# A change to a kernel

A Trainium2 kernel in Tile. Each change is traced through the code before it is run; then its result is given, and at the end why.

## The reference

~~~python
import math
import jax, jax.numpy as jnp
from jax import lax
import numpy as np
D_MODEL = 1024
BATCH = 1
SEQ = 2048
DEPTH = 1
HEAD_DIM = 64
N_Q_HEADS = 8
N_KV_HEADS = 2
GQ = N_Q_HEADS // N_KV_HEADS
WINDOW = 128
BLOCK = 128
ROPE_THETA = 10000.0
D_A = N_Q_HEADS * HEAD_DIM
D_KV = N_KV_HEADS * HEAD_DIM
CHUNK = 128
N_GROUPS = 4
D_B = D_MODEL // 2
GROUP_W = D_B // N_GROUPS
EPS = 1e-6
NEG = -1e30
SPLIT_SIZES = [D_A, D_KV, D_KV, D_A,
               D_B, D_B, D_B,
               2 * D_MODEL]
SPLIT_IDX = [int(s) for s in np.cumsum(SPLIT_SIZES)[:-1]]
D_IN = int(sum(SPLIT_SIZES))
kernel_name = "hybrid_swa_sink_gmlp_gated_block"
def _rms(x, g):
    xf = x.astype(jnp.float32)
    y = xf * lax.rsqrt(jnp.mean(xf * xf, axis=-1, keepdims=True) + EPS)
    return (y * g.astype(jnp.float32)).astype(x.dtype)
def _layernorm(x, g, b):
    xf = x.astype(jnp.float32)
    mu = jnp.mean(xf, axis=-1, keepdims=True)
    var = jnp.mean(jnp.square(xf - mu), axis=-1, keepdims=True)
    y = (xf - mu) * lax.rsqrt(var + EPS)
    return (y * g.astype(jnp.float32) + b.astype(jnp.float32)).astype(x.dtype)
def _rope(t, positions):
    half = HEAD_DIM // 2
    inv_freq = ROPE_THETA ** (-jnp.arange(half, dtype=jnp.float32) / half)
    ang = positions.astype(jnp.float32)[..., None] * inv_freq
    cos = jnp.cos(ang)[:, :, None, :]
    sin = jnp.sin(ang)[:, :, None, :]
    tf = t.astype(jnp.float32)
    t1, t2 = tf[..., :half], tf[..., half:]
    out = jnp.concatenate([t1 * cos - t2 * sin, t2 * cos + t1 * sin], axis=-1)
    return out.astype(t.dtype)
def _band(t):
    b, s, h, d = t.shape
    tb = t.reshape(b, s // BLOCK, BLOCK, h, d)
    prev = jnp.pad(tb[:, :-1], ((0, 0), (1, 0), (0, 0), (0, 0), (0, 0)))
    return jnp.concatenate([prev, tb], axis=2)
def _swa_with_sinks(q, k, v, sinks):
    b, s = q.shape[:2]
    nb = s // BLOCK
    qb = q.reshape(b, nb, BLOCK, N_KV_HEADS, GQ, HEAD_DIM)
    kb, vb = _band(k), _band(v)
    scores = jnp.einsum('bnqkgd,bnjkd->bnkgqj', qb, kb).astype(jnp.float32)
    scores = scores * (1.0 / math.sqrt(HEAD_DIM))
    qi = jnp.arange(BLOCK)[:, None]
    kj = jnp.arange(2 * BLOCK)[None, :]
    rel = qi + BLOCK - kj
    in_win = (rel >= 0) & (rel < WINDOW)
    blk = jnp.arange(nb)[:, None, None]
    valid = in_win[None] & ((blk > 0) | (kj[None] >= BLOCK))
    scores = jnp.where(valid[None, :, None, None], scores, NEG)
    sink = sinks.astype(jnp.float32).reshape(N_KV_HEADS, GQ)[None, None, :, :, None, None]
    sink = jnp.broadcast_to(sink, scores.shape[:-1] + (1,))
    probs = jax.nn.softmax(jnp.concatenate([scores, sink], axis=-1), axis=-1)[..., :-1]
    out = jnp.einsum('bnkgqj,bnjkd->bnqkgd', probs.astype(v.dtype), vb)
    return out.reshape(b, s, N_Q_HEADS * HEAD_DIM)
def _chunked_spatial_gating(u, v, ln_g, ln_b, w_s, b_s):
    b, s, _ = v.shape
    nc = s // CHUNK
    vn = _layernorm(v, ln_g, ln_b).reshape(b, nc, CHUNK, N_GROUPS, GROUP_W)
    causal = jnp.tril(jnp.ones((CHUNK, CHUNK), dtype=bool))
    w = jnp.where(causal[None], w_s, jnp.zeros((), w_s.dtype))
    sv = jnp.einsum('gts,bnsgc->bntgc', w, vn) + b_s.T[None, None, :, :, None]
    return u * sv.reshape(b, s, D_B)
def setup_inputs(seed: int = 0) -> dict:
    key = jax.random.key(seed)
    ks = jax.random.split(key, 18)
    f32 = jnp.float32
    nrm = lambda k, shape, s: jax.random.normal(k, shape, f32) * s
    x = jax.random.normal(ks[0], (BATCH, SEQ, D_MODEL), f32)
    c = jax.random.normal(ks[1], (BATCH, D_MODEL), f32)
    positions = jnp.broadcast_to(jnp.arange(SEQ, dtype=jnp.int32), (BATCH, SEQ))
    return {
        "x": x,
        "c": c,
        "positions": positions,
        "w_ada": nrm(ks[2], (DEPTH, D_MODEL, 3 * D_MODEL), 0.5 * D_MODEL ** -0.5),
        "b_ada": nrm(ks[3], (DEPTH, 3 * D_MODEL), 0.02),
        "g_pre": 1.0 + nrm(ks[4], (DEPTH, D_MODEL), 0.05),
        "g_post": 1.0 + nrm(ks[5], (DEPTH, D_MODEL), 0.05),
        "w_in": nrm(ks[6], (DEPTH, D_MODEL, D_IN), D_MODEL ** -0.5),
        "sinks": nrm(ks[7], (DEPTH, N_Q_HEADS), 1.0),
        "ln_v_g": 1.0 + nrm(ks[8], (DEPTH, D_B), 0.05),
        "ln_v_b": nrm(ks[9], (DEPTH, D_B), 0.02),
        "w_s": nrm(ks[10], (DEPTH, N_GROUPS, CHUNK, CHUNK), CHUNK ** -0.5),
        "b_s": 1.0 + nrm(ks[11], (DEPTH, N_GROUPS, CHUNK), 0.1),
        "w_proj_a": nrm(ks[12], (DEPTH, D_A, D_MODEL), D_A ** -0.5),
        "w_proj_b": nrm(ks[13], (DEPTH, D_B, D_MODEL), D_B ** -0.5),
        "w_out": nrm(ks[14], (DEPTH, D_MODEL, D_MODEL), D_MODEL ** -0.5),
    }
def reference(x, c, positions, w_ada, b_ada, g_pre, g_post, w_in, sinks,
              ln_v_g, ln_v_b, w_s, b_s, w_proj_a, w_proj_b, w_out):
    b, s, _ = x.shape
    c_act = jax.nn.silu(c)
    for l in range(DEPTH):
        ada = (c_act @ w_ada[l] + b_ada[l])[:, None, :]
        shift, scale, gate = jnp.split(ada, 3, axis=-1)
        h = _rms(x, g_pre[l]) * (1.0 + scale) + shift
        proj = h @ w_in[l]
        q, k, v, z_a, u_b, v_b, z_b, g_logits = jnp.split(proj, SPLIT_IDX, axis=-1)
        q = _rope(q.reshape(b, s, N_Q_HEADS, HEAD_DIM), positions)
        k = _rope(k.reshape(b, s, N_KV_HEADS, HEAD_DIM), positions)
        v = v.reshape(b, s, N_KV_HEADS, HEAD_DIM)
        y_a = _swa_with_sinks(q, k, v, sinks[l]) * jax.nn.silu(z_a)
        y_b = _chunked_spatial_gating(jax.nn.gelu(u_b, approximate=False),
                                      jax.nn.gelu(v_b, approximate=False),
                                      ln_v_g[l], ln_v_b[l], w_s[l], b_s[l])
        y_b = y_b * jax.nn.silu(z_b)
        gates = jax.nn.sigmoid(g_logits)
        gate_a, gate_b = jnp.split(gates, 2, axis=-1)
        merged = gate_a * (y_a @ w_proj_a[l]) + gate_b * (y_b @ w_proj_b[l])
        y = merged @ w_out[l]
        x = x + gate * _rms(y, g_post[l])
    return x
_drawn_inputs = setup_inputs
def setup_inputs(seed=0):
    import zlib
    import numpy as np
    out = dict(_drawn_inputs(seed))
    spreads = {}
    factors = {'g_post': 3.502, 'sinks': 37.504, 'ln_v_g': 8.0, 'ln_v_b': 35.317, 'b_s': 2.746}
    for name, (base, spread) in spreads.items():
        noise = np.random.default_rng([zlib.crc32(name.encode()), seed]).standard_normal(out[name].shape)
        drawn = base * np.exp(spread * noise) if base else spread * noise
        out[name] = __import__('jax').numpy.asarray(drawn.astype(out[name].dtype))
    for name, factor in factors.items():
        out[name] = (out[name] * factor).astype(out[name].dtype)
    return out
~~~

## The kernel

This version passes the check below. Parts that the changes do not touch are left out, as marked.

~~~python
import math
from contextlib import ExitStack
import concourse.bass as bass
import concourse.tile as tile
from concourse import mybir
from concourse._compat import with_exitstack
F32 = mybir.dt.float32
F32R = mybir.dt.float32r
I32 = mybir.dt.int32
AF = mybir.ActivationFunctionType
ALU = mybir.AluOpType
AX = mybir.AxisListType
P = 128
D = 1024
KT = D // P
# ... lines 16 to 20 left out
NB = SEQ // P
NEG = -1e30
EPS = 1e-6
SM = 0.125
MAGIC = 12582912.0
NPAIR = 19
LA = 3
C_C, C_BSH, C_BSC, C_GPRE, C_LNG, C_LNB, C_INV, C_SGN = 0, 8, 16, 24, 32, 36, 40, 41
NCOL = 42
def _pieces(v, bits):
    hi = round(v * 2.0**bits) / 2.0**bits
    return hi, v - hi
TWO_PI = 2.0 * math.pi
D1 = math.remainder(2.0**22, TWO_PI)
D0 = math.remainder(2.0**12, TWO_PI)
D1A, D1B = _pieces(D1, 11)
D0A, D0B = _pieces(D0, 11)
P1, P2 = _pieces(TWO_PI, 11)
BANK = ("X", "W", "Y", "X", "Y", "Z", "Y")
FRESH = (True, True, False, False, False, False, False)
NFIRST = 3
NLAST = 2
@with_exitstack
def hybrid_block(ctx: ExitStack, tc: tile.TileContext, xt, x, wada, wgate, wI, wP, wO,
                 colc, rowc, bs, sinks, ws, pos, consts, mcp, out):
    nc = tc.nc
    act, dve, pool, pe, sp = nc.scalar, nc.vector, nc.gpsimd, nc.tensor, nc.sync
    cp = ctx.enter_context(tc.tile_pool(name="cp", bufs=1))
    wp = ctx.enter_context(tc.tile_pool(name="wp", bufs=1))
    sb = ctx.enter_context(tc.tile_pool(name="sb", bufs=1))
    mp = ctx.enter_context(tc.tile_pool(name="mp", bufs=3))
    pX = ctx.enter_context(tc.tile_pool(name="pX", bufs=1, space=bass.MemoryType.PSUM))
    pb = ctx.enter_context(tc.tile_pool(name="pb", bufs=2, space=bass.MemoryType.PSUM))
    pS = ctx.enter_context(tc.tile_pool(name="pS", bufs=1, space=bass.MemoryType.PSUM))
    uid = [0]
# ... lines 56 to 62 stand in the diff
        t = wp.tile([P, 2 * 512], F32R, tag="W", name=nm("W"), bufs=BUFS["W"])
        return t.rearrange("p (a b) -> p a b", a=2)
    def T_new(dt=F32R):
        return sb.tile([P, 8 * 512], dt, tag="T", name=nm("T"), bufs=BUFS["T"])
    def flat(tag, dt=F32):
        return t2(tag, [P, 512], dt)
    def const(shape, name, dt=F32):
        return cp.tile(shape, dt, tag=name, name=name)
    def small(n, tag):
        return mp.tile([P, n], F32, tag=tag, name=nm(tag))
    def bank():
        return pb.tile([P, 512], F32, tag="b", name=nm("b"))
    def dram(name, shape):
        return tc.dram_tile(shape, F32, name=name)
    sS = [[dram(f"sS{n}_{i}", [P, 512]) for i in range(4)] for n in range(NPAIR)]
    hT = [[dram(f"hT{p}_{kt}", [P, 512]) for kt in range(4)] for p in range(7)]
    oT = {p: [dram(f"oT{p}_{kt}", [P, 512]) for kt in range(4)] for p in (1, 2, 4, 6)}
    g_s = [[dram(f"g{f}_{i}", [P, TG]) for i in range(4)] for f in range(16)]
    za_s = [dram(f"za{i}", [P, 4, TG]) for i in range(4)]
    ya_s = [dram(f"ya{i}", [P, 4, TG]) for i in range(4)]
    yb_s = [dram(f"yb{i}", [P, 4, TG]) for i in range(4)]
    m_s = [dram(f"m{i}", [P, KT, TG]) for i in range(4)]
    vb_s = [dram(f"vb{i}", [P, 4, TG]) for i in range(4)]
    vn_s = [dram(f"vn{s}", [P, 8, 512]) for s in range(NS)]
    q_s = [dram(f"q{s}", [P, 2, 4, NT]) for s in range(NS)]
    k_s = dram("k_s", [P, 2, P + SEQ])
    v_s = dram("v_s", [P, NB + 1, P])
    cs_s = [dram(f"cs{i}", [P, TG]) for i in range(2)]
    rs_s = dram("rs_s", [1, NT])
    col = const([P, 48], "col")[:, 0:NCOL]
    sp.dma_start(col, colc)
    ones = const([P, P], "ones")
    dve.memset(ones, 1.0)
    wide = ones[:, None, :].broadcast_to([P, 4, P])
    nhalf = const([P, 16], "nhalf")[:, 0:8]
# ... lines 98 to 100 left out
    ident, mC = cst[:, 0:P], cst[:, P : 2 * P]
    mcpt = const([P, P], "mcpt", I32)
    snk8 = const([P, 16], "snk8")[:, 0:8]
    AS = const([P, 2 * KT], "AS")
    A, SH = AS[:, 0:KT], AS[:, KT : 2 * KT]
    wT = const([P, 4, P], "wT")
    Tt = const([P, 4, P], "Tt")
    BK = {b: pX.tile([P, 512], F32, tag=b, name=f"bank{b}") for b in "XYZW"}
    def pow_rstd(dst, src, scale, eps=EPS):
        n = src.shape[1]
        v = small(n, "pw")
        pool.tensor_scalar(out=v, in0=src, scalar1=scale, scalar2=eps, op0=ALU.mult, op1=ALU.add)
        pool.tensor_tensor(out=dst, in0=v, in1=nhalf[:, :n], op=ALU.pow)
    def sub(o, a, b):
        dve.tensor_tensor(out=o, in0=a, in1=b, op=ALU.subtract)
    def psub(o, a, b, op=ALU.subtract):
        pool.tensor_tensor(out=o, in0=a, in1=b, op=op)
    def add(o, a, b):
        dve.tensor_tensor(out=o, in0=a, in1=b, op=ALU.add)
    def split(src, hi, lo):
        act.copy(hi, src)
        sub(lo, src, hi.bitcast(F32))
    def mm3(o, w, t, kts, start, stop):
        last = kts[-1]
        for kt in kts:
            sl = slice(kt * P, (kt + 1) * P)
            for n, (i, j) in enumerate(((0, 0), (0, 1), (1, 0))):
                pe.matmul(o, w[:, i, sl], t[:, j, kt, :], start=start and kt == kts[0] and n == 0,
                          stop=stop and kt == last and n == 2, skip_group_check=True)
# ... lines 130 to 139 left out
    def want(n):
        while cur["prep"] < min(n + 1, len(preps)):
            k = cur["prep"]
            fetch_to(k + 4)
            low_now()
            ready.append(w_of(preps[k]()))
            while cur["sum"] < min(k + 2, len(sums)):
                for f in sums[cur["sum"]]:
                    f()
                cur["sum"] += 1
            fetch_to(k + 5)
            cur["prep"] += 1
    def w_get():
        n = taken[0]
        taken[0] += 1
        want(n + LA)
        if n + LA >= len(preps):
            low_now()
        w = ready[n]
        ready[n] = None
        return w
    def w_of(src):
        w = w_new()
        act.copy(w[:, 0, :], src)
        due.append(lambda: sub(w[:, 1, :], src, w[:, 0, :].bitcast(F32)))
        return w
    hooks, slot = {}, [0]
    def later(n, f, post=False):
        hooks.setdefault((slot[0] + n, post), []).append(f)
    def do_hooks(post):
        for f in hooks.pop((slot[0], post), ()):
            f()
    def step(body):
        do_hooks(False)
        body()
        do_hooks(True)
        slot[0] += 1
    def fetch(env, key, src, tag="raw"):
        def f():
            r = flat(tag) if tag != "P" else t2("P", [P, 528])[:, 0:512]
            sp.dma_start(r if len(src.shape) == 2 else r.rearrange("p (a b) -> p a b", a=src.shape[1]), src)
            env[key] = r
        return f
    def combos(env, n, first):
# ... lines 184 to 196 stand in the diff
        def s4():
            low_now()
            second(env["A12"], env["A12"], env["A11"])
            keep(3, env["A12"])
        sums.extend([[], [s13, s2], [], [], [s4], [], []] if first else [[s13], [], [s2], [], [s4], [], []])
        preps.extend([lambda k=k: env[k] for k in ("A11", "S1", "A11", "A12", "A21", "A12", "A22")])
    def stream_fresh(quads, n=None):
        env, at = {}, len(preps)
        first = n is not None and n < NFIRST
        plan = [(0, "A11", "raw"), (1, "A21", "raw"), (1, "A22", ("P", "P", "S")[n] if first else "raw"),
                (3, "A12", "S" if first else "raw")]
        if first:
            plan.append((6, "A22", "raw"))
        for off, key, tag in plan:
            loads.append((at + off, fetch(env, key, quads[key], tag)))
        combos(env, n, first)
    def stream_stored(quads, n):
        env, at = {}, len(preps)
        srcs = (quads["A11"], sS[n][0], sS[n][1], quads["A12"], sS[n][2], sS[n][3], quads["A22"])
        for off, src in enumerate(srcs):
            loads.append((at + off, fetch(env, off, src)))
            preps.append(lambda off=off: env[off])
            sums.append([])
    def wI_quads(n):
        return {k: wI[n, i] for i, k in enumerate(("A11", "A12", "A21", "A22"))}
    def m_quads(s, i):
        a, b = m_s[2 * s], m_s[2 * s + 1]
        ts = slice(i * P, (i + 1) * P)
        return {"A11": a[:, 0:4, ts], "A12": a[:, 4:8, ts], "A21": b[:, 0:4, ts], "A22": b[:, 4:8, ts]}
    def by_product(m):
        lo = len(preps) - 7 * m
        for z in (preps, sums):
            z[lo:] = [z[lo + 7 * i + p] for p in range(7) for i in range(m)]
        mine = [(lo + ((k - lo) % 7) * m + (k - lo) // 7, f) for k, f in loads if k >= lo]
        loads[:] = [z for z in loads if z[0] < lo] + sorted(mine, key=lambda z: z[0])
    def presum(n):
        env, q = {}, wI_quads(n)
        for key in ("A11", "A21", "A22", "A12"):
            fetch(env, key, q[key], "x")()
        def s13():
            env["S1"] = flat("S")
            psub(env["S1"], env["A21"], env["A22"], ALU.add)
            psub(env["A21"], env["A11"], env["A21"])
            store(2, sS[n][0], env["S1"])
            store(2, sS[n][2], env["A21"])
        def s2():
            psub(env["A11"], env["S1"], env["A11"])
            store(2, sS[n][1], env["A11"])
        def s4():
            psub(env["A12"], env["A12"], env["A11"])
            store(2, sS[n][3], env["A12"])
# ... lines 248 to 250 left out
    for n in range(NPAIR - NLAST):
        stream_fresh(wI_quads(n), n)
        if n == NFIRST - 1:
            by_product(NFIRST)
# ... lines 255 to 260 left out
    for s in range(NS):
        for j in range(KT):
            for ab in range(2):
                env, at = {}, len(preps)
                loads.append((at, fetch(env, 0, wP[j, ab])))
                preps.append(lambda env=env: env[0])
# ... lines 267 to 272 left out
    def t_load(T, p, n, srcs):
        rs = []
        for src in srcs:
            rs.append(flat("x"))
            sp.dma_start(rs[-1], src)
        def high(k0):
            if k0 == 0:
                T[p] = t_new()
            for kt in (k0, k0 + 1):
                act.copy(T[p][:, 0, kt, :], rs[kt])
        def low(k0):
            for kt in (k0, k0 + 1):
                sub(T[p][:, 1, kt, :], rs[kt], T[p][:, 0, kt, :].bitcast(F32))
# ... lines 286 to 288 left out
    class Block:
        def __init__(self, banks, evac, tag="e"):
            self.b, self.evac, self.tag = banks, evac, tag
        def run(self, p, w, T):
            b = self.b
            mm3(b[BANK[p]], w, T[p], range(2), FRESH[p], False)
            do_hooks("mid")
            mm3(b[BANK[p]], w, T[p], range(2, 4), False, True)
            if p == 0:
                if b["W"] is not b["Y"]:
                    self.copy("Y", "X")
            elif p == 1:
                self.wsb = flat(self.tag)
                act.copy(self.wsb, b["W"])
                if b["W"] is b["Y"]:
                    self.copy("Y", "X")
            elif p == 2:
                if b["Z"] is not b["X"]:
                    self.copy("Z", "Y")
            elif p == 3:
                self.evac("11", b["X"], True)
                if b["Z"] is b["X"]:
                    self.copy("Z", "Y")
            elif p == 4:
                c = flat("e")
                add(c, b["Y"], self.wsb)
                self.evac("22", c, False)
            elif p == 5:
                add(self.wsb, b["Z"], self.wsb)
# ... lines 318 to 320 left out
        def copy(self, to, of):
            act.copy(self.b[to], self.b[of])
    def two_banks(x, y):
        return {"X": x, "Z": x, "Y": y, "W": y}
    ET = mybir.EngineType
    ctx.enter_context(tc.manual_schedule(engines={ET.PE, ET.Pool, ET.Activation, ET.DVE, ET.SP}))
    th = small(KT, "ss")
    cact = const([P, 16], "cact")[:, 0:KT]
    act.activation(out=th, in_=col[:, C_C : C_C + KT], func=AF.Tanh, scale=0.5)
    dve.scalar_tensor_tensor(out=cact, in0=th, scalar=1.0, in1=col[:, C_C : C_C + KT], op0=ALU.add, op1=ALU.mult)
    dve.tensor_scalar(out=cact, in0=cact, scalar1=0.5, scalar2=None, op0=ALU.mult)
    def warm(n):
        for _ in range(n):
            pe.matmul(BK["X"], ones, wide, start=True, stop=True, skip_group_check=True)
# ... lines 335 to 337 left out
    xh = [[None, None] for _ in range(KT)]
    for kt in range(4):
        xh[kt][1] = flat("q") if kt < 3 else ropew[:, 6, :]
        xh[kt][0] = (rg[:, 0:512], rg[:, 512:1024], wT.rearrange("p a b -> p (a b)"), Tt.rearrange("p a b -> p (a b)"))[kt]
    for kt in range(4):
        xh[4 + kt][1] = flat("x")
    for kt in range(4):
        xh[4 + kt][0] = flat("x")
    def x_load(h):
        for kt in range(KT):
            sp.dma_start(xh[kt][h], xt[0, kt][:, h * 512 : (h + 1) * 512])
    def ada_load(hf):
        for kk in range(KT):
            sp.dma_start(adaw[hf][kk // 4][:, kk % 4, :], wada[hf, kk])
    posi = ropew[:, 7, :].bitcast(I32)
    for g in range(NG):
        pool.dma_start(posi[32 * g : 32 * (g + 1), :], pos[g : g + 1, :].broadcast_to([32, TG]))
# ... lines 355 to 358 left out
    def rope_steps():
        a, n1, r, n0, s = (ropew[:, i, :] for i in range(5))
        def tsc(o, i, s1, op0, s2=None, op1=None):
            if op1 is None:
                dve.tensor_scalar(out=o, in0=i, scalar1=s1, scalar2=None, op0=op0)
            else:
                dve.tensor_scalar(out=o, in0=i, scalar1=s1, scalar2=s2, op0=op0, op1=op1)
        def stt(o, i, sc, i1):
            dve.scalar_tensor_tensor(out=o, in0=i, scalar=sc, in1=i1, op0=ALU.mult, op1=ALU.add)
        dve.tensor_copy(a, posi)
        yield
        tsc(a, a, col[:, C_INV : C_INV + 1], ALU.mult)
        yield
        tsc(n1, a, 2.0**-22, ALU.mult, MAGIC, ALU.add)
        yield
        tsc(n1, n1, -MAGIC, ALU.add)
# ... lines 375 to 377 left out
        tsc(n0, r, 2.0**-12, ALU.mult, MAGIC, ALU.add)
        yield
        tsc(n0, n0, -MAGIC, ALU.add)
# ... lines 381 to 383 left out
        tsc(a, r, MAGIC * 2.0**-11, ALU.add)
        yield
        tsc(a, a, -MAGIC * 2.0**-11, ALU.add)
# ... lines 387 to 397 left out
        dve.tensor_tensor(out=a, in0=s, in1=r, op=ALU.add)
        yield
        tsc(a, a, 1.0 / TWO_PI, ALU.mult, MAGIC, ALU.add)
        yield
        tsc(a, a, -MAGIC, ALU.add)
# ... lines 403 to 407 left out
        dve.tensor_tensor(out=r, in0=s, in1=r, op=ALU.add)
# ... lines 409 to 417 left out
        tsc(a, a, -1.0, ALU.mult, math.pi / 2, ALU.add)
        yield
        act.activation(out=a, in_=a, func=AF.Sin)
        sp.dma_start(cs_s[0], a)
    rope_it = rope_steps()
    def rope_do(n):
        for _ in range(n):
            next(rope_it, None)
    sq, rbs, rs0 = [None, None], [None, None], [None, None]
    def squares(h, kts):
        for kt in kts:
            if kt == 0:
                sq[h] = flat("e")
                act.activation(out=sq[h], in_=xh[kt][h], func=AF.Square)
            else:
                t = flat("m")
                act.activation(out=t, in_=xh[kt][h], func=AF.Square)
                add(sq[h], sq[h], t)
    def rstd(h, b):
        for i in range(4):
            pe.matmul(b[:, 2 * i : 2 * i + 2], sq[h][:, i * P : (i + 1) * P], ones[:, 0:2],
                      start=True, stop=True, skip_group_check=True)
        ss = small(4, "ss")
        dve.tensor_copy(ss, b[:, 0:8].rearrange("p (t two) -> p t two", two=2)[:, :, 0])
        rs0[h] = small(4, "rs")
        pow_rstd(rs0[h], ss, 1.0 / D)
    def rstd_out(h, b):
        for i in range(4):
            pe.matmul(b[:, i * P : (i + 1) * P], rs0[h][:, i : i + 1].broadcast_to([P, P]), ident,
                      start=True, stop=True, skip_group_check=True)
        rbs[h] = flat("e")
        act.copy(rbs[h], b)
    def xn(kt, h):
        dve.tensor_tensor(out=xh[kt][h], in0=xh[kt][h], in1=rbs[h], op=ALU.mult)
# ... lines 452 to 481 stand in the diff
        c1 = slice(kt, kt + 1)
        act.activation(out=xh[kt][h], in_=xh[kt][h], func=AF.Identity, scale=A[:, c1], bias=SH[:, c1])
    T = [None] * 7
    def t_src(p, kt):
        return (xh[kt][0], xh[kt][0], xh[kt][0], xh[kt + 4][0], xh[kt][1], xh[kt + 4][1], xh[kt + 4][0])[p]
    def t_y(p, kt):
        if p < 4:
            h_raw(kt + 4 * (p > 1), (0, 1, 1, 0)[p])
    def t_d(p, kt):
        if p in (1, 2, 4, 6):
            a = (None, xh[kt][1], xh[kt + 4][1], None, xh[kt + 4][1], None, xh[kt + 4][0])[p]
            b = xh[kt][1] if p == 4 else xh[kt][0]
            sub(t_src(p, kt), a, b)
    def t_hi(p, kt):
        if kt == 0 and T[p] is None:
            T[p] = t_new()
        act.copy(T[p][:, 0, kt, :], t_src(p, kt))
    def t_lo(p, kt):
        sub(T[p][:, 1, kt, :], t_src(p, kt), T[p][:, 0, kt, :].bitcast(F32))
    def t_part(p, i):
        if i < 4:
            t_y(p, i)
        if 1 <= i < 5:
            t_d(p, i - 1)
            t_hi(p, i - 1)
# ... lines 507 to 536 stand in the diff
            g = 2 * s + h
            for i, key in enumerate("cs"):
                t = flat("m")
                for r in range(4):
                    at = 64 * (r // 2) + r % 2
                    sp.dma_start(t[at : at + 64 : 2, :] if at < 64 else t[at:P:2, :], cs_s[i][32 * g : 32 * (g + 1), :])
                if key == "s":
                    later(3, lambda t=t: act.activation(out=t, in_=t, func=AF.Copy, scale=col[:, C_SGN : C_SGN + 1]))
                ropet[key, h] = t
    def setup_sgu():
        sp.dma_start(wT, ws)
        sp.dma_start(Tt.rearrange("p g t -> p (g t)"), bs.broadcast_to([P, 512]))
        def mask():
            pool.affine_select(out=wT, in_=wT, pattern=[[0, 4], [1, P]], compare_op=ALU.is_ge, fill=0.0,
                               base=0, channel_multiplier=-1)
        def go():
            rw = bank()
            pe.matmul(rw, ones, wT.rearrange("p g t -> p (g t)"), start=True, stop=True)
            later(1, lambda: fin(rw))
        def fin(rw):
            for g in range(4):
                dve.scalar_tensor_tensor(out=Tt[:, g, :], in0=rw[:, g * P : (g + 1) * P],
                                         scalar=col[:, C_LNB + g : C_LNB + g + 1], in1=Tt[:, g, :],
                                         op0=ALU.mult, op1=ALU.add)
        later(3, mask)
        later(5, go, True)
    def zero_heads():
        z = flat("S")
        pool.memset(z, 0.0)
        sp.dma_start(k_s[:, :, 0:P], z[:, 0 : 2 * P].rearrange("p (a b) -> p a b", a=2))
        sp.dma_start(v_s[:, 0, :], z[:, 0:P])
    def half(key):
        return int(key[1]) - 1
    def ft(key):
        return int(key[0]) - 1
    def store(n, dst, t):
        later(n, lambda: sp.dma_start(dst, t))
    def ev_vb(s, c0):
        def ev(key, src, psum):
            t = flat("e") if psum else src
# ... lines 577 to 579 left out
    def ln_step(s, i):
# ... lines 581 to 583 left out
        def turn():
            st["b"] = bank()
            for c in range(4):
                pe.transpose(st["b"][:, c * P : (c + 1) * P], t[:, c, :], ident)
# ... lines 588 to 593 left out
        def norm():
            mv, rv = st["mv"]
            vn = flat("q")
# ... lines 597 to 601 left out
    def rope_finish(h, R, put_out, wait):
        st = {}
        def turn():
            st["hi"] = flat("x", F32R)
# ... lines 606 to 608 left out
        def mix():
            psub(st["rot"], st["rot"], ropet["s", h], ALU.mult)
            dve.tensor_tensor(out=R, in0=R, in1=ropet["c", h], op=ALU.mult)
        def both():
            add(R, R, st["rot"])
            act.copy(st["hi"], R)
        def low():
            sub(R, R, st["rot"])
# ... lines 617 to 621 left out
    def rope_in(src, psum, tag):
        if not psum:
            return src
        R = flat(tag)
        act.copy(R, src)
        return R
    def ev_kv(s):
        def ev(key, src, psum):
# ... lines 630 to 636 left out
            else:
                t = src
                if psum:
                    t = flat("e")
                    act.copy(t, src)
                def turn():
                    b = bank()
                    for c in range(4):
                        pe.transpose(b[:, c * P : (c + 1) * P], t[:, c * P : (c + 1) * P], ident)
                    def out_():
                        o = flat("qS"[s])
                        act.copy(o, b)
# ... lines 649 to 661 left out
    def silu2(src, dst, psum, then=None):
        act.activation(out=dst, in_=src, func=AF.Tanh, scale=0.5)
        def go():
            dve.scalar_tensor_tensor(out=dst, in0=dst, scalar=1.0, in1=src, op0=ALU.add, op1=ALU.mult)
# ... lines 666 to 668 left out
    def ev_za(s, g0):
        def ev(key, src, psum):
            t = flat("e")
# ... lines 672 to 674 left out
    def ev_g(s, j):
        def ev(key, src, psum):
            t = flat("e") if psum else src
# ... lines 678 to 684 left out
    def ev_uz(s, c, st):
        def sv(h):
            b = bank()
# ... lines 688 to 690 left out
        def sv_out(h, b):
            t = flat("x")
            dve.scalar_tensor_tensor(out=t.rearrange("p (c t) -> p c t", c=4),
                                     in0=b.rearrange("p (c t) -> p c t", c=4),
                                     scalar=col[:, C_LNG + c : C_LNG + c + 1],
                                     in1=Tt[:, c, None, :].broadcast_to([P, 4, P]), op0=ALU.mult, op1=ALU.add)
# ... lines 697 to 704 left out
        def ev(key, src, psum):
            h = half(key)
            if ft(key) == 0:
                t = flat("e") if psum else src
# ... lines 709 to 712 left out
            else:
                t = st["z", h] = flat("e")
                silu2(src, t, psum, (lambda: fin(h)) if ("u", h) in st else None)
        return ev
    def att_block(b):
# ... lines 718 to 735 left out
        def scores(kv):
            q, k = st.pop(("qk", kv))
            S = pS.tile([P, 2, 512], F32, tag="s", name=nm("s"))
            for g in range(4):
                o = S[:, g // 2, (g % 2) * 256 : (g % 2 + 1) * 256]
                pe.matmul(o, q[:, g, :], k[:, 0, :], start=True, stop=False)
                pe.matmul(o, q[:, g, :], k[:, 1, :], start=False, stop=True)
            st["S", kv] = S.rearrange("p b (k j) -> p (b k) j", k=2)
        def top(kv):
            S4 = st["S", kv]
            if b == 0:
                dve.memset(S4[:, :, 0:P], NEG)
            dve.copy_predicated(S4[:, :, 0:P], mcpt[:, None, :].broadcast_to([P, 4, P]), S4[:, :, P : 2 * P])
# ... lines 749 to 753 left out
        def exps(kv, gs):
# ... lines 755 to 757 left out
            for g in gs:
                act.activation(out=st["P", kv][:, g, :], in_=st["S", kv][:, g, 0 : P + 1], func=AF.Exp, scale=SM,
# ... lines 760 to 767 left out
        def trans(kv):
            t = st["t", kv] = bank()
            for g in range(4):
                pe.transpose(t[:, g * P : (g + 1) * P], st["P", kv][:, g, 0:P], ident)
        def masks(kv):
            t = st["t", kv]
            pc, pp = flat("m"), flat("m")
            dve.tensor_tensor(out=pc.rearrange("p (m j) -> p m j", m=4), in0=t.rearrange("p (m j) -> p m j", m=4),
                              in1=mC[:, None, :].broadcast_to([P, 4, P]), op=ALU.mult)
            sub(pp, t, pc)
            st["pv", kv] = (pp, pc)
        def pv():
            o, v = bank(), st["v"]
# ... lines 781 to 799 left out
    def h1_stats(i):
        for h in range(2):
            t = flat("S")
# ... lines 803 to 805 left out
    def h1_rstd():
        ss, rs = small(8, "ss"), small(8, "rs")
        s2 = ss1.rearrange("p (i two) -> p i two", two=2)
        psub(ss, s2[:, :, 0], s2[:, :, 1], ALU.add)
        pow_rstd(rs, ss, 1.0 / D)
        pool.dma_start(rs_s.rearrange("o (t p) -> p (o t)", p=P), rs)
        pool.dma_start(rg, rs_s.broadcast_to([P, NT]))
    def h1_step(kt):
        hs = []
        for k in (kt, kt + 4):
            for h in range(2):
                hs.append(flat("x"))
# ... lines 818 to 821 left out
        def shifted(i):
            k = kt + 4 * (i // 2)
            act.activation(out=hs[i], in_=hs[i], func=AF.Identity, scale=A[:, k : k + 1], bias=SH[:, k : k + 1])
# ... lines 825 to 828 left out
    def keep_T(dst, kt, hs, plain, n):
        a1, a2, b1, b2 = hs
        st = {}
        def one(key, a, b, p):
            def f():
                st[key] = flat("S")
                psub(st[key], a, st[b] if isinstance(b, str) else b)
# ... lines 836 to 845 left out
    def o_step(kt):
        hs = []
        for k in (kt, kt + 4):
            for h in range(2):
                hs.append(flat("x"))
                sp.dma_start(hs[-1], wO[k][:, h * 512 : (h + 1) * 512])
        keep_T(oT, kt, hs, False, 3)
    def gate_step(kk):
        for h in range(2):
            w = flat("S")
            sp.dma_start(w, wgate[kk][:, h * 512 : (h + 1) * 512])
            o = rg[:, h * 512 : (h + 1) * 512]
            def go(w=w, o=o):
                if kk == 0:
                    dve.tensor_scalar(out=o, in0=w, scalar1=cact[:, 0:1], scalar2=None, op0=ALU.mult)
                else:
                    dve.scalar_tensor_tensor(out=o, in0=w, scalar=cact[:, kk : kk + 1], in1=o, op0=ALU.mult, op1=ALU.add)
            later(3, go)
    def gate_end(h):
        sl = slice(h * 512, (h + 1) * 512)
        bg, gp = flat("S"), flat("S")
        sp.dma_start(bg, rowc[0:1, sl].broadcast_to([P, 512]))
        sp.dma_start(gp, rowc[1:2, sl].broadcast_to([P, 512]))
        o = rg[:, sl]
        def go():
            b = bank()
            pe.matmul(b, ones, o, start=True, stop=True)
            later(1, lambda: fin(b))
        def fin(b):
            dve.tensor_tensor(out=o, in0=b, in1=bg, op=ALU.add)
# ... lines 876 to 886 left out
    def g_load(s, j):
        for h in range(2):
            ga, gb = flat("m"), flat("e")
# ... lines 890 to 892 left out
    def gated(t, b):
        dve.scalar_tensor_tensor(out=t, in0=t, scalar=1.0, in1=b, op0=ALU.add, op1=ALU.mult)
    def merge(s, j, h):
        ga, gb = gts.pop((s, j, h))
        add(ga, ga, gb)
        store(1, m_s[2 * s + h][:, j, :], ga)
    def run_all():
        nonlocal T
        for s in range(NS):
            uz = [{} for _ in range(4)]
            kinds = [lambda: ev_vb(s, 0), lambda: ev_vb(s, 2), lambda: ev_kv(s), lambda: ev_q(s, 0), lambda: ev_g(s, 0),
                     lambda: ev_q(s, 2), lambda: ev_za(s, 0), lambda: ev_za(s, 2)]
            kinds += [lambda c=c: ev_uz(s, c, uz[c]) for c in range(4)]
            kinds += [lambda j=j: ev_g(s, j) for j in range(1, 8)]
            if s == 0:
                later(19, setup_sgu)
                later(22, zero_heads)
            later((18, 12)[s], lambda s=s: load_rope(s))
            for i in range(8):
                later((22, 17)[s] + 3 * i, lambda i=i: ln_step(s, i))
            for c in range(4):
                later(52 + 7 * c, lambda c=c: uz_load(s, c, uz[c]))
            for i in range(8):
                for off, post, f in att_block(s * 8 + i):
                    later(62 + 8 * i + off, f, post)
            if s == 0:
                for i in range(8):
                    later(30 + 5 * i, lambda i=i: h1_stats(i))
                later(71, h1_rstd)
                for kt in range(4):
                    later(76 + 10 * kt, lambda kt=kt: h1_step(kt))
                for i in range(NLAST):
                    later(91 + 10 * i, lambda i=i: presum(NPAIR - NLAST + i))
            else:
                for kk in range(KT):
                    later(30 + 7 * kk, lambda kk=kk: gate_step(kk))
                for h in range(2):
                    later(87 + 4 * h, lambda h=h: gate_end(h))
                for kt in range(4):
                    later(86 + 8 * kt, lambda kt=kt: o_step(kt))
            n0 = 0
            if s == 0:
                n0 = NFIRST
                S = pS.tile([P, 2, 512], F32, tag="s", name=nm("s"))
# ... lines 937 to 951 stand in the diff
                    later(3, lambda kt=kt: xn(4 + kt, 1), True)
                later(4, lambda: dve.tensor_scalar(out=snk8, in0=snk8, scalar1=1.0 / SM, scalar2=None, op0=ALU.mult))
                for i in range(6):
                    later(4, lambda i=i: t_part(2, i), i > 2)
                for p in range(3, 7):
# ... lines 957 to 963 stand in the diff
                        step(lambda: blks[i].run(p, w, T))
            for n in range(n0, NPAIR - NLAST):
                blk = Block(BK, kinds[n]())
                for p in range(7):
                    w = w_get()
                    step(lambda: blk.run(p, w, T))
            bks = [two_banks(BK["X"], BK["W"]), two_banks(BK["Y"], BK["Z"])]
            blks = [Block(bks[i], kinds[NPAIR - NLAST + i]()) for i in range(NLAST)]
            nT = [None] * 7
            for p in range(7):
                if s == 0:
                    t_load(nT, p, 2, hT[p])
                elif p < 4:
                    t_load(nT, p, 2, yab(0, p))
                for i in range(NLAST):
                    w = w_get()
                    step(lambda: blks[i].run(p, w, T))
            T = nT
        for s in range(NS):
            Y4, nT = T, [None] * 7
            g_load(s, 0)
            for j in range(KT):
                if j % 2 == 0:
                    bk = [BK["X"], BK["Y"], BK["Z"], BK["W"]]
                else:
                    S = pS.tile([P, 2, 512], F32, tag="s", name=nm("s"))
                    bk = [S[:, 0, :], bank(), S[:, 1, :], bank()]
                for p in range(4):
                    if p % 2 == 0:
                        w = w_get()
                    if p == 3 and j + 1 < KT:
                        g_load(s, j + 1)
                    if s == 0:
                        if j in (1, 2, 3) and p == 0:
                            t_load(nT, j - 1, 2, yab(1, j - 1))
                        elif j == KT - 1 and p == 0:
# ... lines 1000 to 1002 left out
                    elif j == KT - 1:
# ... lines 1004 to 1010 left out
            T = nT
        for s in range(NS):
            for i in range(4):
                blk = Block(BK, ev_out(s, i))
                for p in range(7):
                    w = w_get()
                    step(lambda: blk.run(p, w, T))
# ... lines 1018 to 1022 left out
    def ev_out(s, i):
        st = {}
        for r in range(2):
            row = s * 8 + r * 4 + i
            st[r] = ([], small(2, "yss"), {})
            def get(r=r, row=row):
                for f in range(2):
                    st[r][0].append(flat("x"))
                    sp.dma_start(st[r][0][f], x[row][:, f * 512 : (f + 1) * 512])
            later(1 + r, get)
        def ev(key, src, psum):
            r, f = ft(key), half(key)
            xr, ss, ys = st[r]
            junk = flat("m")
            act.activation(out=junk, in_=src, func=AF.Square, accum_out=ss[:, f : f + 1])
            y = ys[f] = flat("e") if psum else src
# ... lines 1039 to 1041 left out
        def scale_of(r):
            xr, ss, ys = st[r]
            e0, v, ry = small(1, "e0"), small(1, "pw"), small(1, "ry")
            pool.tensor_scalar(out=e0, in0=ss[:, 0:1], scalar1=1.0 / D, scalar2=16.0 * EPS, op0=ALU.mult, op1=ALU.add)
            pool.tensor_scalar(out=v, in0=ss[:, 1:2], scalar1=1.0 / D, scalar2=e0, op0=ALU.mult, op1=ALU.add)
            pool.tensor_tensor(out=ry, in0=v, in1=nhalf[:, 0:1], op=ALU.pow)
            later(1, lambda: finish(r, ry))
        def finish(r, ry):
            xr, ss, ys = st[r]
            row = s * 8 + r * 4 + i
            for f in range(2):
                dve.scalar_tensor_tensor(out=xr[f], in0=ys[f], scalar=ry, in1=xr[f], op0=ALU.mult, op1=ALU.add)
# ... lines 1054 to 1056 left out
def _layout(inputs):
# ... lines 1058 to 1062 left out
    r["xt"] = f(x.reshape(NS, NT, KT, P).transpose(0, 2, 3, 1))
    r["x"] = f(x.reshape(NB, P, D))
    wada = a["w_ada"][0].reshape(KT, P, 3, KT, P)
    r["wada"] = f(wada[:, :, :2].reshape(KT, P, 2, 2, 512).transpose(3, 0, 1, 2, 4)).reshape(2, KT, P, 1024)
    r["wgate"] = f(wada[:, :, 2]).reshape(KT, P, D)
# ... lines 1068 to 1078 left out
    for j in range(1, KT):
        cols += gates(j)
    q = np.concatenate(cols, axis=1).reshape(2, 4, P, NPAIR, 2, P)
    r["wI"] = f(q.transpose(3, 4, 0, 2, 1, 5)).reshape(NPAIR, 4, P, 512)
    pa = a["w_proj_a"][0][heads].reshape(4, P, KT, P)
    pb = a["w_proj_b"][0].reshape(4, P, KT, P)
    r["wP"] = f(np.stack([pa, pb]).transpose(3, 0, 2, 1, 4)).reshape(KT, 2, P, 512)
    r["wO"] = f(a["w_out"][0].reshape(KT, P, D))
    col = np.zeros((P, NCOL), np.float32)
    ba = a["b_ada"][0].reshape(3, KT, P)
    col[:, C_C : C_C + 8] = a["c"][0].reshape(KT, P).T
    col[:, C_BSH : C_BSH + 8] = ba[0].T
    col[:, C_BSC : C_BSC + 8] = ba[1].T
    col[:, C_GPRE : C_GPRE + 8] = a["g_pre"][0].reshape(KT, P).T
    col[:, C_LNG : C_LNG + 4] = a["ln_v_g"][0].reshape(4, P).T
    col[:, C_LNB : C_LNB + 4] = a["ln_v_b"][0].reshape(4, P).T
    inv = np.float32(10000.0) ** (-np.arange(32, dtype=np.float32) / np.float32(32))
    col[:, C_INV] = np.tile(inv, 4)
    col[:, C_SGN] = np.tile(np.float32([-1.0, 1.0]), 64)
    r["colc"] = col
    r["rowc"] = f(np.stack([a["b_ada"][0][2048:], a["g_post"][0]]))
    r["bs"] = f(a["b_s"][0].reshape(1, 512))
    r["sinks"] = f(a["sinks"][0].reshape(1, 8))
    r["ws"] = f(a["w_s"][0].transpose(2, 0, 1))
    r["pos"] = f(a["positions"].reshape(NG, TG))
    i = np.arange(P)
    le = (i[:, None] <= i[None, :]).astype(np.float32)
    r["consts"] = f(np.concatenate([np.eye(P, dtype=np.float32), le], axis=1))
    r["mcp"] = (i[None, :] <= i[:, None]).astype(np.int32)
    return r
_ORDER = ["xt", "x", "wada", "wgate", "wI", "wP", "wO", "colc", "rowc", "bs", "sinks", "ws", "pos", "consts", "mcp"]
def kernel(**inputs):
    import numpy as _np
    import concourse.bacc as _bacc
    import concourse.tile as _tile
# ... lines 1114 to 1120 stand in the diff
        arrays[f"in_{name}"] = a
        args.append(nc.dram_tensor(f"in_{name}", a.shape, _mybir.dt.from_np(a.dtype), kind="ExternalInput").ap())
    args.append(nc.dram_tensor("out_0", (SEQ, D), _mybir.dt.float32, kind="ExternalOutput").ap())
    with _tile.TileContext(nc) as tc:
        hybrid_block(tc, *args)
    r = _run(nc, [arrays], core_ids=[0])
    return r.results[0]["out_0"].reshape(1, SEQ, D)
~~~

## The check

Each version is built for the chip and then run in the instruction-level simulator with its race detector on. The run must end, and the outputs must be finite and agree with the reference within bounds. A version can fail by a data race, a semaphore race, a deadlock, NaN or inf, wrong values, a read of memory that it has not written, or a refusal by the build. The simulator fills memory that was never written with NaN and refuses most reads of bytes that still belong to an earlier tile. Tile gives a tile its slot at its first write; tiles of one tag take their slots in the order in which the code first writes them, while other ready work may be reordered; a deadlock over slots is found when the kernel is built.

## Change 1, to the kernel above

~~~diff
--- before.py
+++ after.py
@@ -56,7 +56,7 @@
     def nm(s):
         uid[0] += 1
         return f"{s}_{uid[0]}"
-    BUFS = {"T": 7, "W": 4, "raw": 6, "S": 4, "e": 6, "m": 4, "x": 8, "q": 3, "v": 1, "P": 2}
+    BUFS = {"T": 7, "W": 4, "raw": 8, "S": 4, "e": 6, "m": 4, "x": 10, "q": 5, "v": 1, "P": 2}
     def t2(tag, shape, dt=F32):
         return sb.tile(shape, dt, tag=tag, name=nm(tag), bufs=BUFS[tag])
     def w_new():
@@ -184,13 +184,16 @@
         def keep(i, t):
             if n is not None:
                 later(1, lambda: sp.dma_start(sS[n][i], t))
+        second = sub if first else psub
         def s13():
             s1 = env["S1"] = flat("S")
-            psub(s1, env["A21"], env["A22"], ALU.add)
-            psub(env["A21"], env["A11"], env["A21"])
+            if first:
+                add(s1, env["A21"], env["A22"])
+            else:
+                psub(s1, env["A21"], env["A22"], ALU.add)
+            second(env["A21"], env["A11"], env["A21"])
             keep(0, s1)
             keep(2, env["A21"])
-        second = sub if first else psub
         def s2():
             second(env["A11"], env["S1"], env["A11"])
             keep(1, env["A11"])
@@ -452,30 +455,26 @@
     rows = {}
     def ada_row(hf, kks):
         if hf not in rows:
-            rows[hf] = [bank(), bank()]
+            rows[hf] = bank()
         for kk in kks:
             for i in range(2):
-                pe.matmul(rows[hf][i][0:64, :], cact[:, kk : kk + 1].broadcast_to([P, 64]),
+                pe.matmul(rows[hf][64 * i : 64 * (i + 1), :], cact[:, kk : kk + 1].broadcast_to([P, 64]),
                           adaw[hf][kk // 4][:, kk % 4, i * 512 : (i + 1) * 512],
                           start=kk == 0, stop=kk == KT - 1, skip_group_check=True)
     def ada_rows_out(hf):
-        rows[hf, "sb"] = rs = [flat("e"), flat("e")]
-        for i in range(2):
-            act.copy(rs[i][0:64, :], rows[hf][i][0:64, :])
+        rows[hf, "sb"] = flat("e")
+        act.copy(rows[hf, "sb"], rows[hf])
     def ada_fin(hf):
-        rs = rows[hf, "sb"]
         o = bank()
-        for i in range(2):
-            for kt in range(4):
-                c = (i * 4 + kt) * 2
-                pe.matmul(o[:, c : c + 2], rs[i][0:64, kt * P : (kt + 1) * P], ident[0:64, 0:2],
-                          start=True, stop=True, skip_group_check=True)
-        o2 = o[:, 0:16].rearrange("p (n two) -> p n two", two=2)[:, :, 0]
+        for kt in range(4):
+            pe.matmul(o[:, 2 * kt : 2 * kt + 2], rows[hf, "sb"][:, kt * P : (kt + 1) * P], ident[:, 0:P:64],
+                      start=True, stop=True, skip_group_check=True)
+        o2 = o[:, 0:8].rearrange("p (n two) -> p two n", two=2)
         c4 = slice(4 * hf, 4 * hf + 4)
         def tt(dst, a, b, op):
             dve.tensor_tensor(out=dst, in0=a, in1=b, op=op)
-        tt(SH[:, c4], o2[:, 0:4], col[:, C_BSH + 4 * hf : C_BSH + 4 * hf + 4], ALU.add)
-        tt(A[:, c4], o2[:, 4:8], col[:, C_BSC + 4 * hf : C_BSC + 4 * hf + 4], ALU.add)
+        tt(SH[:, c4], o2[:, 0], col[:, C_BSH + 4 * hf : C_BSH + 4 * hf + 4], ALU.add)
+        tt(A[:, c4], o2[:, 1], col[:, C_BSC + 4 * hf : C_BSC + 4 * hf + 4], ALU.add)
         dve.scalar_tensor_tensor(out=A[:, c4], in0=A[:, c4], scalar=1.0, in1=col[:, C_GPRE + 4 * hf : C_GPRE + 4 * hf + 4],
                                  op0=ALU.add, op1=ALU.mult)
     def h_raw(kt, h):
@@ -507,30 +506,32 @@
         if i >= 2:
             t_lo(p, i - 2)
     T[0], T[1] = t_new(), t_new()
-    rope_do(10)
     squares(0, range(KT))
-    warm(8)
+    warm(10)
     ada_row(0, range(0, 1))
     rstd(0, BK["Z"])
-    rope_do(6)
-    ada_row(0, range(1, 4))
+    rope_do(7)
+    ada_row(0, range(1, 2))
     rstd_out(0, BK["W"])
-    ada_row(0, range(4, 8))
+    ada_row(0, range(2, 8))
     for kt in range(KT):
         xn(kt, 0)
-    want(NFIRST - 1)
+    want(0)
     low_now()
+    rope_do(7)
+    squares(1, range(2))
     ada_load(1)
     cur["cap"] = 1 << 30
     sp.dma_start(mcpt, mcp)
     sp.dma_start(snk8, sinks.broadcast_to([P, 8]))
     ada_rows_out(0)
-    squares(1, range(2))
     warm(2)
     ada_fin(0)
+    squares(1, range(2, 4))
     for i in range(6):
         t_part(0, i)
-    squares(1, range(2, KT))
+    want(NFIRST - 1)
+    squares(1, range(4, KT))
     ropet = {}
     def load_rope(s):
         for h in range(2):
@@ -937,15 +938,15 @@
                 bks = [two_banks(BK["X"], BK["W"]), two_banks(BK["Y"], BK["Z"]), two_banks(S[:, 0, :], S[:, 1, :])]
                 blks = [Block(bks[i], kinds[i](), "mme"[i]) for i in range(NFIRST)]
                 def second_half():
-                    rstd(1, BK["Z"])
-                    ada_row(1, range(3))
+                    ada_row(1, range(2))
                     rstd_out(1, BK["W"])
                     for kt in range(4):
                         xn(kt, 1)
                     for i in range(6):
                         t_part(1, i)
-                    ada_row(1, range(3, 8))
+                    ada_row(1, range(2, 8))
                     ada_rows_out(1)
+                later(2, lambda: rstd(1, BK["Z"]), "mid")
                 later(2, second_half, True)
                 later(3, lambda: ada_fin(1), "mid")
                 for kt in range(4):
@@ -957,7 +958,7 @@
                     for i, (n, post) in enumerate(((-3, True), (-3, True), (-2, False), (-2, True), (-1, False), (-1, True))):
                         later(3 * p + n, lambda p=p, i=i: t_part(p, i), post)
                 for n in range(5, 15):
-                    later(n, lambda n=n: rope_do(1 if n < 14 else 3))
+                    later(n, lambda n=n: rope_do(1 if n < 14 else 26))
                 for p in range(7):
                     for i in range(NFIRST):
                         w = w_get()
@@ -1114,7 +1115,7 @@
     from concourse import mybir as _mybir
     from concourse.bass_utils import run_bass_kernel_spmd as _run
     data = _layout(inputs)
-    nc = _bacc.Bacc("TRN2", target_bir_lowering=False, num_devices=1)
+    nc = _bacc.Bacc("TRN2", target_bir_lowering=False, num_devices=1, dynamic_dma_scratch_size=4096)
     arrays, args = {}, []
     for name in _ORDER:
         a = data[name]
~~~

### Trace

1. The hunks in order.
- `BUFS`: "raw" 6→8, "x" 8→10, "q" 3→5 slots in pool `sb`.
- `combos`: for the first three streams, `s13` moves from Pool (`psub`) to DVE (`add`, `sub`); tiles `S1`, `A11`, `A21`, `A22`.
- `ada_row`, `ada_rows_out`, `ada_fin`: one `pb` bank per half instead of two, outputs on partitions 0:64 and 64:128, one "e" tile, four K=128 matmuls against `ident[:, 0:P:64]`, a new view `o2`.
- Prologue: `rope_do` 10+6 becomes 7+7, `want(0)` early, `want(NFIRST - 1)` after `t_part(0, i)`, `squares(1, ...)` in three pieces, `warm(10)`.
- `second_half`: `rstd(1, BK["Z"])` moves from hook (2, post) to (2, "mid").
- Last rope hook: 3→26 steps.
- `dynamic_dma_scratch_size=4096`.

2. SBUF space, per partition. Six more slots of 2048 B add 12288 B; the scratch falls from 16384 to 4096 B and frees 12288 B. Limit: a little under 229376 − 4096 = 225280 B.
- `sb`: T slot from `T_new`, `[P, 8 * 512]` F32R = 16384 B × 7 = 114688. Raw 8, S 4, e 6, m 4, x 10, q 5 = 37 × 2048 = 75776. P 2 × 2112 = 4224.
- `wp`: 4 × 4096 = 16384.
- `cp`, printed: col 192, ones 512, nhalf 64, cst 1024, mcpt 512, snk8 64, AS 64, wT 2048, Tt 2048, cact 64 = 6592. `rg` has 1024 columns, 4096.
- Sum: 221760 B, leaving about 3,400 B for "v", the `mp` tags and `ss1`, some of whose sizes are in left-out lines.
- The old sum was 209472 against about 212,800, the same margin. Headroom is unchanged to the byte, since no tile of "raw", "x" or "q" in the printed code exceeds `[P, 512]` fp32.

3. Do Pool-queue DMAs fit the smaller descriptor carveout? The Trainium skill, "Debugging Trainium Hangs", names too many descriptors for the carveout as a cause of hangs on the Pool queue. The printed Pool DMAs are `posi[32 * g : ...]` (32 rows each), `rs_s.rearrange("o (t p) -> p (o t)", p=P)` (128 × 8 single elements, 1024 descriptors of 16 B = 16384 B a side) and `rg` (128 rows). The rings span 16 partitions a side, 16 × 4096 = 65536 B. The largest DMA takes a quarter of that. The exact limit the builder applies is not printed.

4. `combos`. `second` is now bound before `s13`. With `first`, `sums` holds `[s13, s2]` at offset 1: `add(s1, A21, A22)`, `sub(A21, A11, A21)`, then `sub(A11, S1, A11)`. The formulas equal the `psub` forms, and A11 is read by `s13` before `s2` overwrites it in program order. All operands are SBUF tiles starting at partition 0, legal for DVE, and Tile carries the dependencies.

5. Two groups in one bank. For kk=0, i=0 writes partitions 0:64 with `start=True`, then i=1 writes 64:128 with `start=True`. Does the second start erase the first group? The Trainium skill, "PSUM — Partial Sum Buffer", gives the zero region as the bank times the quadrants written, and groups in different quadrants are independent. i=0 covers quadrants 0–1, i=1 quadrants 2–3. These are column tiles at 0 and 64 with the same K=128 rows, not different row tiles. Trips kk=1..7 add where bits are set. Matmuls in between (`rstd` to Z, `rstd_out` to W) hit other banks. All 128 × 512 values are written before `act.copy(rows[hf, "sb"], rows[hf])`.

6. `ada_fin` values. Partition 0 of the copy holds the i=0 row (shift), partition 64 the i=1 row (scale). `ident[:, 0:P:64]` is `[128, 2]`, columns 0 and 64. So `o[m, 2kt]` = shift[kt·128+m] and `o[m, 2kt+1]` = scale[kt·128+m]; the other partitions are finite and meet zeros. In `"p (n two) -> p two n"`, `o2[:, 0]` is columns 0,2,4,6 and `o2[:, 1]` columns 1,3,5,7. These match `SH` and `A` as before. The four `start=True` matmuls use disjoint columns and never accumulate. The stride of 64 lies along the free dimension and stays in the row.

7. Slots of `bank()`, two. The row bank is held from kk=0 to the copy, and `o` takes the other. Demand drops from three tiles to two per half.

8. Slots of "e", six. Prologue: `sq[0]`, `rbs[0]`, then `sq[1]` at `squares(1, range(2))`, then the row copy. `sq[0]` is free after `rstd(0, ...)`, `rbs[0]` after `xn(kt, 0)`. Demand is one tile lower per half than before. `squares(1, range(2))` reads `xh[0..1][1]`; the `x_load` calls are in left-out lines 355–358, and no printed line between the old and new place writes `xh[kt][1]`. Every square still precedes `xn(kt, 1)`.

9. `want`. `want(0)` runs k=0: `w_of(A11)` of stream 0, then sums 0 and 1, which after `by_product(3)` are the empty offset-0 lists. `low_now()` issues the pending low half. `want(2)` runs k=1,2; k=2 runs sum 3, `[s13, s2]` of stream 0, after that `w_of` and its `low_now` ordering as before. These loads now come after `cur["cap"] = 1 << 30`; `fetch_to` is left out. The first `w_get` calls `want(3)`, reaching `fetch_to(8)`, so loads up to 7 one call earlier add no new demand, and "raw" has two more slots. A22 of stream 2 and A12 use "S" and "P" at unchanged counts.

10. `rstd(1, BK["Z"])` at (2, "mid"). Slot 0 is block 0, p=0 (X, copy into W). Slot 1 is block 1 (`BK["Y"]`, `copy("Y", "X")` into `BK["Z"]`). Slot 2 is block 2, on `S[:, 0, :]`. Does clobbering Z lose data? Block 1's p=1 at slot 4 writes Z with `FRESH[1]` true, and `if b["W"] is b["Y"]: self.copy("Y", "X")` sits under p == 1; at p=0 the test `b["W"] is not b["Y"]` is false, so the slot-1 copy named above does not occur. Z is idle until slot 4. The open group on `S[:, 0, :]` is in another bank. `rs0[1]` is written before `rstd_out(1, ...)` in the post hook, and the chain PE→DVE→Pool→PE has no cycle.

11. Rope. The generator gets 14 + 9 + 26 = 49 calls against 16 + 9 + 3 = 28; `next(rope_it, None)` makes the excess harmless. It ends at slot 14, before `load_rope(0)` at slot 18. It uses `ropew[:, 0:5]` and `posi`, apart from `xh[3][1]` in row 6. The lifetime of `ropew` ends at the same slot as before.

12. Weighing. No printed line yields a certain fault. The riskiest new access is the shared bank in `ada_row`, closed by `rows[hf][64 * i : 64 * (i + 1), :]`, which keeps the groups in separate quadrants. Remaining possibilities are a refusal over the 4096 B scratch or a slot deadlock from the reordered prologue. The version should pass.

Verdict before the run: it passes the check (chance of passing: 77 in 100).

### Result

The version passed the check. It also gave the right result on a Trainium2 chip.

## Why change 1 passed

A near version produced NaN or inf:

~~~text
NonfiniteError: cs0_288 has 16384 nan elements, 100%
~~~

From that version to this one:

~~~diff
--- before.py
+++ after.py
@@ -511,5 +511,5 @@
     ada_row(0, range(0, 1))
     rstd(0, BK["Z"])
-    rope_do(6)
+    rope_do(7)
     ada_row(0, range(1, 2))
     rstd_out(0, BK["W"])
@@ -519,5 +519,5 @@
     want(0)
     low_now()
-    rope_do(5)
+    rope_do(7)
     squares(1, range(2))
     ada_load(1)
@@ -959,5 +959,5 @@
                         later(3 * p + n, lambda p=p, i=i: t_part(p, i), post)
                 for n in range(5, 15):
-                    later(n, lambda n=n: rope_do(1 if n < 14 else 3))
+                    later(n, lambda n=n: rope_do(1 if n < 14 else 26))
                 for p in range(7):
                     for i in range(NFIRST):
~~~

The riskiest place is the rope generator. `rope_steps()` advances one `yield` per `next(rope_it, None)`, and its last printed segment ends in `sp.dma_start(cs_s[0], a)`. Only after that write may `load_rope` read `cs_s[i][32 * g : 32 * (g + 1), :]`, for s=0 at slot 18. The rule comes from the code: the `rope_do` calls must exhaust the generator.

The original issues 10 + 6 + 9 + 3 = 28 calls. The near version issues 6 + 5 + 9 + 3 = 23. Its message says `cs0_288` is 100% NaN, 16384 elements. That is likely one 32-partition slice of 512 columns, read by `load_rope` from a tensor that was never stored. The simulator fills unwritten memory with NaN.

This version issues 7 + 7 + 9 + 26 = 49. `rope_do(1 if n < 14 else 26)` closes the risk at slot 14, and the default in `next` absorbs the excess calls. The generator needs more than 23 calls and at most 28. With 7 + 7 and the old 3, the total of 26 falls in that open range (not run).

The shared bank in `ada_row` holds because `rows[hf][64 * i : 64 * (i + 1), :]` uses separate quadrants, which the Trainium skill, "PSUM — Partial Sum Buffer", states are independent.

The trace in hindsight. Step 11 decided it: 49 calls against 28, ending before `load_rope(0)`. Step 12 named `ada_row` as riskiest, but the near version's NaN points to the rope count.

Step 9 is false in "A22 of stream 2 and A12 use "S" and "P"": in `stream_fresh` both take "S", and "P" holds the first A22 load of streams 0 and 1.

Step 10's "`copy("Y", "X")` into `BK["Z"]`" at slot 1 is false: `b["W"] is b["Y"]`, so p=0 copies nothing, in slot 0 too; the step corrected slot 1 only.

Steps 2, 3, 8 and 9 rested on left-out lines. The pass settles the scratch size and the slot deadlock.

To carry over. When a change moves or resizes the calls that step a generator through `next(it, None)`, add up the calls before and after. Confirm that the total still reaches the generator's last store before the first read of what it stores.
